# A change to a kernel

A Trainium2 kernel in raw Bass. Each change is traced through the code before it is run; then its result is given, and at the end why.

## The inputs

From the reference program:

~~~python
D_MODEL = 1024
BATCH = 1
SEQ = 256
DEPTH = 4
GRID_W = 64
CTX_LEN = 256
N_MIXERS = 3
N_LAYERS_A = (DEPTH + 2) // 3
N_LAYERS_B = (DEPTH + 1) // 3
N_LAYERS_C = DEPTH // 3
Q_BLOCK = 128
ROPE_BASE = 10000.0
NORM_EPS = 1e-6
FFN_HIDDEN = ((8 * D_MODEL + 3 * 256 - 1) // (3 * 256)) * 256
DA_HEAD_DIM = 64
DA_HEADS = D_MODEL // (2 * DA_HEAD_DIM)
DA_V_DIM = 2 * DA_HEAD_DIM
DA_SUBLN_EPS = 1e-5
RW_HEAD = 64
RW_HEADS = D_MODEL // RW_HEAD
RW_DECAY_LORA = 64
RW_AAA_LORA = 64
RW_GATE_LORA = 160
RW_GN_EPS = 64e-5
MLA_HEADS = 16
MLA_Q_LORA = 256
MLA_KV_LORA = 128
MLA_NOPE = 64
MLA_ROPE = 32
MLA_V = 64
kernel_name = 'hybrid_diffattn_rwkv7_mla_prefix_dit'
~~~

The reference program's inputs, by name, type and shape:

~~~text
x: float32 [1, 256, 1024]
c: float32 [1, 1024]
ctx: float32 [1, 256, 1024]
c_ctx: float32 [1024]
ada_w: float32 [4, 1024, 6144]
ada_b: float32 [4, 6144]
norm1_g: float32 [4, 1024]
norm2_g: float32 [4, 1024]
ffn_w1: float32 [4, 1024, 2816]
ffn_w3: float32 [4, 1024, 2816]
ffn_w2: float32 [4, 2816, 1024]
final_norm_g: float32 [1024]
da_wqkv: float32 [2, 1024, 3072]
da_lambda: float32 [2, 4, 64]
da_subln_g: float32 [2, 128]
da_wo: float32 [2, 1024, 1024]
rw_mu: float32 [1, 6, 1024]
rw_wrkv: float32 [1, 3, 1024, 1024]
rw_w0: float32 [1, 2, 1024]
rw_w1: float32 [1, 2, 1024, 64]
rw_w2: float32 [1, 2, 64, 1024]
rw_a0: float32 [1, 2, 1024]
rw_a1: float32 [1, 2, 1024, 64]
rw_a2: float32 [1, 2, 64, 1024]
rw_g1: float32 [1, 1024, 160]
rw_g2: float32 [1, 160, 1024]
rw_k_k: float32 [1, 1024]
rw_k_a: float32 [1, 1024]
rw_r_k: float32 [1, 16, 64]
rw_lnx_g: float32 [1, 1024]
rw_lnx_b: float32 [1, 1024]
rw_wo: float32 [1, 1024, 1024]
mla_wdown: float32 [1, 1024, 416]
mla_q_norm_g: float32 [1, 256]
mla_wuq: float32 [1, 256, 1536]
mla_kv_norm_g: float32 [1, 128]
mla_wukv: float32 [1, 128, 2048]
mla_wo: float32 [1, 1024, 1024]
~~~

## The kernel

This version passes the check below. Parts that the changes do not touch are left out, as marked.

~~~python
import math
from contextlib import ExitStack
import numpy as np
import concourse.bass as bass
from concourse import mybir
D, T, NL, DEPTH = 1024, 512, 256, 4
KT = D // 128
F = 2816
FT = F // 128
GRID_W = 64
LAYERS = ("da", "rw", "mla", "da")
NEXP = math.exp(-0.5)
# ... lines 13 to 51 left out
    for name, dim, lo, width in (("da", 64, 0, 128), ("mla", 32, 64, 96)):
# ... lines 53 to 75 left out
    def __init__(self, sem, names, primed=0):
        self.sem, self.names, self.primed, self.per = sem, {n: i for i, n in enumerate(names)}, primed, len(names)
        self.next = 0
    def at(self, name, round_):
        return (round_ + self.primed) * self.per + self.names[name] + 1
    def hit(self, name):
        assert self.names[name] == self.next % self.per, (name, self.next)
        self.next += 1
        return self.sem, 1
class Chain:
    def __init__(self, sem, eng):
        self.sem, self.eng, self.start, self.base, self.n = sem, eng, 0, 0, 0
    def link(self, ins):
        ins.then_inc(self.sem, 1)
        self.n += 1
    def wait(self):
        self.eng.wait_ge(self.sem, self.base + self.n)
    def loop(self, i, per):
        self.start += self.n
        self.per, self.n = per, 0
        self.base = self.start + i * per
    def end(self, times):
        assert self.n == self.per, (self.n, self.per)
        self.start += self.per * times
        self.base, self.n = self.start, 0
def hybrid_dit(nc, a, out, depth=DEPTH):
    fp32 = mybir.dt.float32
    u32 = mybir.dt.uint32
    ALU = mybir.AluOpType
    ACT = mybir.ActivationFunctionType
    AX = mybir.AxisListType.X
    ds = bass.ds
    with ExitStack() as ctx:
        def sb(name, shape):
            return ctx.enter_context(nc.sbuf_tensor(name, shape, fp32))
        def sem(name):
            return ctx.enter_context(nc.semaphore(name))
        XT = sb("XT", [128, KT, T])
        H = sb("H", [128, KT, T])
        BIG = sb("BIG", [128, 24, T])
        Y = sb("Y", [128, KT, T])
        RING = sb("RING", [128, 2, 2048])
        CST = sb("CST", [128, N_CONST])
        PV = sb("PV", [128, N_PARAM])
        RWP = sb("RWP", [128, 14, 8])
        MOD = sb("MOD", [128, DEPTH, 2, 48])
        GAIN = sb("GAIN", [128, DEPTH, 2, 2, 8])
        COND = sb("COND", [128, KT, 2])
        NLAM = sb("NLAM", [128, 2])
        GSUB = sb("GSUB", [128, 2])
        RSTD = sb("RSTD", [128, T])
        SCR = sb("SCR", [128, 19300])
        PS = ctx.enter_context(nc.psum_tensor("PS", [128, 8, 512], fp32))
        def sl(i):
            return slice(i, i + 1) if isinstance(i, int) else ds(i, 1)
        def scr(lo, *shape):
            n = int(np.prod(shape))
            v = SCR[:, lo:lo + n]
            if len(shape) == 2:
                v = v.rearrange("p (a b) -> p a b", a=shape[0])
            if len(shape) == 3:
                v = v.rearrange("p (a b c) -> p a b c", a=shape[0], b=shape[1])
            if len(shape) == 4:
                v = v.rearrange("p (a b c d) -> p a b c d", a=shape[0], b=shape[1], c=shape[2])
            return v
        def squares(q):
            return BIG[:, 0:8, :] if q % 2 else Y[:, :, :]
        def cst(name):
            lo, hi = CONST_COLS[name]
            return CST[:, lo:hi]
        def pv(name):
            lo, hi = PARAM_COLS[name]
            return PV[:, lo:hi]
        def eps(i):
            lo, _ = CONST_COLS["eps"]
            return CST[:, lo + i:lo + i + 1]
        ident, ones, heads = cst("ident"), cst("ones"), cst("heads")
        level = cst("level").rearrange("p (l t) -> p l t", l=LEVELS)
        ring = [RING[:, 0, :], RING[:, 1, :]]
        TOK = BIG[:, 0:8, :].rearrange("p a b -> p (a b)").rearrange("p (t c) -> p t c", t=4)
        PROWS = scr(0, 4, 128)
        LV = SCR[:, 512:1024]
# ... lines 158 to 164 stand in the diff
        VH = scr(1024, 4, 128)
        ROT = scr(1536, 2, NL)
        PR = scr(2048, 2, 2, T)
        WT = scr(4096, 2, 4, T)
        OS, SQ, RSB = scr(8192, T), scr(8704, T), scr(9216, T)
        MX, NM, SM, RC = scr(9728, 2, 2), scr(9732, 2, 2), scr(9736, 2, 2), scr(9740, 2, 2)
        KM = scr(9800, 2, T)
        QM = QK
        WQH, WKH = scr(10824, 2, 2, 96), scr(11208, 2, 64)
        DQ, DKV, CQ, CKV = scr(11336, 2, T), scr(12360, T), scr(12872, 2, T), scr(13896, T)
        RS2 = scr(14408, 2, T)
        DR = scr(15432, T)
        SQM = scr(15944, 3, T)
        SX = scr(0, KT, T)
        XS = [scr(4096, KT, T), scr(8192, KT, T)]
        SIGS = scr(0, 4, T)
        PA, RK = SIGS[:, 0:2, :], SIGS[:, 2, :]
        CUM, PI = scr(2048, 2, T), scr(3072, 2, T)
        KNORM = PI[:, 0, :]
        XXT, TT = Y[:, 0:4, :], Y[:, 4:8, :]
        XX = TT
        RHSB = TT[:, 0, 0:256].rearrange("p (z h d) -> p z h d", z=2, h=2)
        STQ = TT[:, 0, 256:384].rearrange("p (z d) -> p z d", z=2)
        UB = TT[:, 1, :].rearrange("p (z j h d) -> p z j h d", z=2, j=2, h=2)
        ST = TT[:, 2, :].rearrange("p (z j d) -> p z j d", z=2, j=2)
        YS, YC, YSQ, YRS = (TT[:, i, :] for i in range(4))
        AR = scr(4096, 2, 2, T)
        KB = scr(6144, 2, 2, T)
        KBT = scr(8192, 2, 2, 4, 128)
        Hf = H[:, :, :].rearrange("p a b -> p (a b)")
        KAR = [[Hf[:, (0 + h) * 1024:(1 + h) * 1024].rearrange("p (c x t) -> p c x t", c=4, x=2) for h in range(2)],
               [scr(10240 + h * 1024, 4, 2, 128) for h in range(2)]]
        BAR = [[Hf[:, (2 + h) * 1024:(3 + h) * 1024].rearrange("p (c x t) -> p c x t", c=4, x=2) for h in range(2)],
               [scr(12288 + h * 1024, 4, 2, 128) for h in range(2)]]
        VS, VC, KKN = scr(14336, 4, 128), scr(14848, T), scr(15872, T)
        W2S, A2S, G2S = scr(15360, 128), scr(15488, 128), scr(15616, 2, 128)
        TW, TA, TG = scr(16384, T), scr(16896, T), scr(17408, 2, T)
        BON = scr(18432, T)
        HT, QS, QQ = scr(18944, 2, 4), scr(18952, 2, 4), scr(18960, 2, 3)
        PN = scr(18968, 14)
        PF = scr(18984, 14)
        FREE = scr(19240, 32)
        setup_in, out_done = sem("setup_in"), sem("out_done")
        slot_in = [sem("slot0_in"), sem("slot1_in")]
        x_ready, setup_pe, setup_act, setup_dve = sem("x_ready"), sem("setup_pe"), sem("setup_act"), sem("setup_dve")
        lin_mm, lin_ev = sem("lin_mm"), sem("lin_ev")
        ada_mm, ada_ev, ada_dma, ada_tr, ada_mod = (sem("ada_mm"), sem("ada_ev"), sem("ada_dma"), sem("ada_tr"),
                                                    sem("ada_mod"))
        norm_act = Line(sem("norm_act"), [f"sq{k}" for k in range(KT)] + ["rs"])
        norm_pe = Line(sem("norm_pe"), ["ms"])
        norm_dve = Line(sem("norm_dve"), ["h"])
        up_pe = Line(sem("up_pe"), ["gate0", "gate1", "lin0", "lin1"])
        up_act = Line(sem("up_act"), ["e0", "e1"])
        up_dve = Line(sem("up_dve"), ["s0", "s1", "g0", "g1"], primed=1)
        down_mm = sem("down_unit_mm")
        da = []
        for nq in (4, 2):
            tag = f"da{nq}_"
            pe_names = ["rot", "s0", "s1", "tr0"] + (["s2"] if nq == 4 else []) + ["tr1", "pv_lat"] + \
                (["s3", "tr2", "tr3", "pv_ctx"] if nq == 4 else []) + ["ms"]
            act_names = ["p0", "p1", "wt0"] + (["p2", "wt1", "p3", "wt2", "wt3"] if nq == 4 else ["wt1"]) + \
                ["os", "sq", "rs"]
            dve_names = ["qk", "mx0", "mx1", "w0"] + (["mx2", "w1", "mx3", "w2", "w3"] if nq == 4 else ["w1"]) + ["y"]
            da.append((Line(sem(tag + "pool"), ["vs", "qk"]), Line(sem(tag + "pe"), pe_names, primed=1),
                       Line(sem(tag + "act"), act_names, primed=1), Line(sem(tag + "dve"), dve_names, primed=1)))
        rw_xs = Line(sem("rw_xs"), [f"xs{i}" for i in range(6)])
        rw_lora = sem("rw_lora_act")
        rw_tg = sem("rw_tg")
        rw_pool = Line(sem("rw_pool"), ["w", "v", "g"])
        units = [(z, h) for z in range(2) for h in range(2)]
        units = [(z, h) for z in range(2) for h in range(2)]
        fe_pe = Line(sem("fe_pe"), ["ss", "uw", "ua", "kbt0", "kbt1", "vt", "bon"], primed=1)
        fe_act = Line(sem("fe_act"), ["kk2", "sig", "kkr", "ex0", "ex1", "q", "eye", "kbt0", "kbt1", "vc"], primed=1)
        fe_dve = Line(sem("fe_dve"), ["ssr", "sig", "rk", "kb0", "kb1", "ar0", "ar1", "bo"], primed=1)
        pe_names = [f"sc{z}{h}{x}" for z, h in units for x in "KB"] + [f"X0{z}{h}" for z, h in units]
        dve_names, act_names = [], [f"X0{z}{h}" for z, h in units]
        for z, h in units:
            dve_names += [f"m{z}{h}K", f"m{z}{h}B", f"x{z}{h}"]
        for lv in range(1, LEVELS):
            for x in ["T"] + ["V"] * (lv >= 5) + ["X"] * (lv < LEVELS - 1):
# ... lines 245 to 269 left out
        primed = [up_dve, fe_pe, fe_act, fe_dve, rw_pe, rw_dve, rw_act, ml_pe, ml_act, ml_dve] + [x for s in da for x in s[1:]]
        rows = lambda w: w.rearrange("(k p) n -> p k n", p=128)
        def cols(w, width):
            nk = w.shape[0] // 128
            def load(eng, u, slot):
                dst = ring[slot][:, 0:nk * width].rearrange("p (k n) -> p k n", k=nk)
                return [eng.dma_start(dst, rows(w)[:, :, ds(u * width, width)])]
# ... lines 277 to 365 left out
        def _(sp):
# ... lines 367 to 393 left out
            for p in phases:
                if p.name.endswith("dn"):
                    l = int(p.name[0])
                    w2 = rows(a["ffn_w2"][l])
                    def load_dn(i, m, freed):
# ... lines 399 to 401 left out
                        sp.dma_start(dst, w2[:, lo:hi, ds((i * 2 + m // 3) * 256, 256)]).then_inc(slot_in[m % 2], 16)
# ... lines 403 to 427 left out
        def _(pe):
# ... lines 429 to 484 left out
            def diff_attention(l, inst):
                nq = 4 if inst == 0 else 2
                pool, me, act, dve = da[inst]
                with pe.Fori(0, 8) as n:
                    pe.wait_ge(act.sem, act.at("rs", n - 1))
                    for x in range(2):
                        last = mm(PS[:, 0, x * NL:(x + 1) * NL], cst("rot_da"), BIG[:, ds(n + 8 * x, 1), 0:NL],
# ... lines 492 to 797 left out
            def ffn(l, width):
                p = P[f"{l}up"]
                with pe.Fori(0, 11) as i:
                    for j in range(2):
                        wait_unit(pe, p, i, j)
                        w = ring[j].rearrange("p (k n) -> p k n", k=KT)
                        for half in range(2):
                            pe.wait_ge(up_dve.sem, up_dve.at(("s0", "s1", "g0", "g1")[2 * j + half], i + (11 * l - 1)))
# ... lines 806 to 810 left out
                pe.wait_ge(up_dve.sem, up_dve.at("g1", 11 * l + 10))
                with pe.Fori(0, 2) as i:
                    for m in range(6):
# ... lines 814 to 817 left out
                        for half in range(2):
# ... lines 819 to 821 left out
                            for k in range(lo, hi):
                                last = mm(PS[:, t, 0:width], w[:, k - lo, half * 128:(half + 1) * 128],
                                          BIG[:, k, 0:width], start=k == 0, stop=k == FT - 1)
                        last.then_inc(down_mm, 1)
            for l in range(depth):
# ... lines 827 to 845 left out
                channel_tiles(P[f"{l}o"], BIG[:, 8:16, :] if LAYERS[l] == "rw" else Y, width)
# ... lines 847 to 864 left out
        def _(act):
# ... lines 866 to 868 left out
            ac(SIG, PV[:, 0:16], ACT.Exp, scale=-1.0).then_inc(setup_act, 1)
            ac(LVE, LVS, ACT.Exp).then_inc(setup_act, 1)
            def rsqrt(dst, src, scale, e, hit):
                ch.link(ac(dst, src, ACT.Ln, scale=scale, bias=e))
                ch.wait()
                ac(dst, dst, ACT.Exp, scale=-0.5).then_inc(*hit)
# ... lines 875 to 880 left out
            def ada(l):
                if l:
                    act.wait_ge(ada_dma, 16 * l)
                with act.Fori(0, 12) as i:
                    for j in range(2):
                        act.wait_ge(ada_mm, i * 2 + (24 * l + j + 1))
                        ac(MODROW[:, ds(i * 512 + j * 256, 256)], PS[0:2, 5 + j, 0:256], ACT.Copy).then_inc(ada_ev, 1)
            def copy_channel(p, dst, width=T):
                with act.Fori(0, p.n // 2) as i:
                    for t in range(4):
                        act.wait_ge(lin_mm, i * 4 + (p.m0 + t + 1))
                        ac(dst[:, ds(i * 4 + t, 1), 0:width], PS[:, t, 0:width], ACT.Copy).then_inc(lin_ev, 1)
            def copy_token(p):
                with act.Fori(0, p.n // 2) as i:
                    for j in range(2):
                        for t in range(4):
                            act.wait_ge(lin_mm, i * 8 + (p.m0 + 4 * j + t + 1))
                            ac(VTOK[:, t, ds(i * 512 + j * 256, 256)], PS[:, t, 0:256], ACT.Copy).then_inc(lin_ev, 1)
            def probs(line, pe_, dve_, name, n, before, qt, b, scale):
# ... lines 900 to 902 left out
                for m in range(2):
                    last = ac(PR[:, qt % 2, m, keys], PS[:, b + m, keys], ACT.Exp, bias=NM[:, qt % 2, m:m + 1],
                              scale=scale, accum_out=SM[:, qt % 2, m:m + 1])
                last.then_inc(*line.hit(name))
            def diff_attention(inst):
# ... lines 908 to 910 left out
                with act.Fori(0, 8) as n:
                    ch.loop(n, 1)
# ... lines 913 to 940 left out
                    ch.end(8)
            def rwkv(l):
                copy_channel(P[f"{l}r"], BIG[:, 0:8, :])
                copy_channel(P[f"{l}k"], BIG[:, 8:16, :])
                copy_token(P[f"{l}v"])
                p = P[f"{l}lora_in"]
                for t, (dst, m, f, s) in enumerate(((TW, 128, ACT.Tanh, 1.0), (TA, 128, ACT.Copy, 1.0),
                                                    (TG[:, 0, :], 128, ACT.Exp, -1.0), (TG[:, 1, :], 32, ACT.Exp, -1.0))):
                    act.wait_ge(lin_mm, p.m0 + t + 1)
                    ac(dst[0:m], PS[0:m, t, :], f, scale=s).then_inc(lin_ev, 1)
                act.wait_ge(rw_tg, 2)
                def key_squares(n):
                    act.wait_ge(rw_pool.sem, rw_pool.at("w", n))
                    act.wait_ge(fe_dve.sem, fe_dve.at("ar1", n - 1))
                    ac(KKN, BIG[:, sl(n + 8), :], ACT.Square, scale=PN[:, 4:5]).then_inc(*fe_act.hit("kk2"))
                def hidden(n):
                    for i in range(4):
                        if i % 2 == 0:
                            act.wait_ge(fe_pe.sem, fe_pe.at(("uw", "ua")[i // 2], n))
                        last = ac(SIGS[:, i, :], PS[:, (1 + i) % 4, :], ACT.Tanh, scale=0.5, bias=PN[:, 8 + i:9 + i])
                    last.then_inc(*fe_act.hit("sig"))
                def key_norm(n):
                    act.wait_ge(fe_dve.sem, fe_dve.at("ssr", n))
                    ch.link(ac(KNORM, KNORM, ACT.Ln))
                    ch.wait()
                    ac(KNORM, KNORM, ACT.Exp, scale=-0.5).then_inc(*fe_act.hit("kkr"))
                def decays(n, z):
                    act.wait_ge(rw_cum.sem, rw_cum.at(f"c{z}", n))
                    ac(PI[:, z, :], CUM[:, z, :], ACT.Exp, scale=NEXP)
                    ac(CUM[:, z, :], CUM[:, z, :], ACT.Exp, scale=-NEXP)
                    ac(PA[:, z, :], PA[:, z, :], ACT.Exp, scale=-NEXP).then_inc(*fe_act.hit(f"ex{z}"))
                    if z:
                        ac(QS, HT, ACT.Exp, scale=-NEXP).then_inc(*fe_act.hit("q"))
                def keys(n):
                    act.wait_ge(rw_pe.sem, rw_pe.at("y3", n - 1))
                    ac(XXT.rearrange("p u (c t) -> p (u c) t", c=4), ident.unsqueeze(1).to_broadcast([128, 16, 128]), ACT.Copy
# ... lines 977 to 1001 left out
                            if lv in (3, 4):
                                decays(following, lv - 3)
                    for j in range(CHUNKS):
                        pe(f"r{j}1")
                        ac(RHSB[:, 1], PS[:, 5, 0:128].rearrange("p (h d) -> p h d", h=2), ACT.Copy).then_inc(*me.hit(f"r{j}"))
                        pe(f"u{j}1")
                        ac(UB[:, 1, j % 2], PS[:, 5, 0:128].rearrange("p (h d) -> p h d", h=2), ACT.Copy
                           ).then_inc(*me.hit(f"u{j}"))
                    pe("y3")
                    ac(YS, PS[:, 7, :], ACT.Copy).then_inc(*me.hit("ys"))
                    if following is not None:
                        keys(following)
                    dve("yc")
                    ac(YSQ, YC, ACT.Square).then_inc(*me.hit("ysq"))
                    if following is not None:
                        values(following)
                    pe("var")
                    rsqrt(YRS, PS[:, 6, :], 1.0 / 64, eps(2), me.hit("yrs"))
                key_squares(0)
                hidden(0)
                key_norm(0)
                decays(0, 0)
                decays(0, 1)
                keys(0)
                values(0)
                with act.Fori(0, 7) as n:
                    ch.loop(n, 2)
                    scans(n, n + 1)
                    ch.end(7)
                scans(7, None)
            def mla(l):
                p = P[f"{l}down"]
                for t, dst in enumerate((DQ[:, 0, :], DQ[:, 1, :], DKV, DR[64:96, :])):
                    act.wait_ge(lin_mm, p.m0 + t + 1)
                    src = PS[64:96, t, :] if t == 3 else PS[:, t, :]
                    ac(dst, src, ACT.Copy).then_inc(lin_ev, 1)
                act.wait_ge(lin_ev, p.t0 + 8)
                for i, src in enumerate((DQ[:, 0, :], DQ[:, 1, :], DKV)):
                    ac(SQM[:, i, :], src, ACT.Square).then_inc(*mla_act.hit(f"sq{i}"))
                act.wait_ge(mla_pe.sem, mla_pe.at("ms", 0))
                ch.link(ac(RS2[:, 0, :], PS[:, 4, :], ACT.Ln, scale=1.0 / 256, bias=eps(0)))
                ch.link(ac(RS2[:, 1, :], PS[:, 5, :], ACT.Ln, scale=1.0 / 128, bias=eps(0)))
                ch.wait()
                ac(RS2, RS2, ACT.Exp, scale=-0.5).then_inc(*mla_act.hit("rs"))
                me, pe_, dve = ml_act, ml_pe, ml_dve
                for hf in range(2):
                    for t in range(4):
                        act.wait_ge(mla_v_pe, 4 * hf + t + 1)
                        ac(VTOK[:, t, hf * 512:(hf + 1) * 512], PS[:, t, :], ACT.Copy).then_inc(mla_v_act, 1)
                    with act.Fori(4 * hf, 4 * hf + 4) as n:
                        act.wait_ge(pe_.sem, pe_.at("s3", n - 1))
                        for hh in range(2):
                            act.wait_ge(pe_.sem, pe_.at(f"q{hh}", n))
                            ac(QM[0:96, hh, :], PS[0:96, hh, :], ACT.Copy).then_inc(*me.hit(f"q{hh}"))
                        act.wait_ge(pe_.sem, pe_.at("k", n))
                        ac(KM[0:64], PS[0:64, 3:5, :], ACT.Copy).then_inc(*me.hit("k"))
                        def pr(qt):
                            before = (qt - 2, n) if qt >= 2 else (qt + 2, n - 1)
                            probs(me, pe_, dve, f"p{qt}", n, before, qt, 1 + 2 * (qt % 2), 96 ** -0.5)
                        def wt(qt):
                            kt = slice(0, 4) if qt < 2 else slice(2, 4)
                            act.wait_ge(pe_.sem, pe_.at(f"tr{qt}", n))
                            if qt % 2 == 0:
                                act.wait_ge(pe_.sem, pe_.at("pv_lat" if qt == 0 else "pv_ctx", n - 1))
                            for hh in range(2):
                                last = ac(WT[:, hh, kt, qt * 128:(qt + 1) * 128],
                                          PS[:, 5 + hh, :].rearrange("p (k q) -> p k q", k=4)[:, kt, :], ACT.Copy)
                            last.then_inc(*me.hit(f"wt{qt}"))
                        pr(0)
                        pr(1)
                        wt(0)
                        pr(2)
                        wt(1)
                        pr(3)
                        wt(2)
                        wt(3)
                        act.wait_ge(pe_.sem, pe_.at("pv_ctx", n))
                        ac(Y[:, ds(n, 1), :], PS[:, 7, :], ACT.Copy).then_inc(*me.hit("y"))
            def ffn(l, width):
                with act.Fori(0, 11) as i:
# ... lines 1082 to 1088 stand in the diff
                kind = LAYERS[l]
                if kind == "da":
                    copy_channel(P[f"{l}q"], BIG[:, 0:8, :], T if l == 0 else NL)
                    copy_channel(P[f"{l}k"], BIG[:, 8:16, :])
                    copy_token(P[f"{l}v"])
                    diff_attention(0 if l == 0 else 1)
                if kind == "rw":
                    rwkv(l)
                if kind == "mla":
                    mla(l)
                width = T if l < DEPTH - 1 else NL
                norm(2 * l + 1, width)
                ffn(l, width)
            norm(2 * depth, NL)
        @block.gpsimd
        def _(pool):
            copy, tt = nc.gpsimd.tensor_copy, nc.gpsimd.tensor_tensor
            ch = Chain(sem("pool_chain"), pool)
            def diff_attention(l, inst):
                nq = 4 if inst == 0 else 2
                me, pe_, act, dve = da[inst]
                pool.wait_ge(lin_ev, P[f"{l}v"].t0 + 20)
                with pool.Fori(0, 8) as n:
                    last_pe = "pv_ctx" if nq == 4 else "pv_lat"
                    pool.wait_ge(pe_.sem, pe_.at(last_pe, n - 1))
                    copy(VH, VTOK[:, :, ds(n * 128, 128)]).then_inc(*me.hit("vs"))
                    if nq == 4:
                        copy(QK[:, 0, NL:T], BIG[:, ds(n, 1), NL:T])
                    copy(QK[:, 1, NL:T], BIG[:, ds(n + 8, 1), NL:T])
                    tt(QK[:, 0, 0:NL], BIG[:, ds(n, 1), 0:NL], cst("cos_da"), ALU.mult)
                    tt(QK[:, 1, 0:NL], BIG[:, ds(n + 8, 1), 0:NL], cst("cos_da"), ALU.mult).then_inc(*me.hit("qk"))
            def rwkv(l):
                p = P[f"{l}lora_out"]
                wait_unit(pool, p, 0, 0)
                wait_unit(pool, p, 0, 1)
                pool.wait_ge(rw_tg, 2)
                with pool.Fori(0, 8) as n:
                    pool.wait_ge(fe_dve.sem, fe_dve.at("ar1", n - 1))
                    pool.wait_ge(fe_pe.sem, fe_pe.at("ua", n - 1))
                    copy(W2S, ring[0][:, ds(n * 128, 128)])
                    copy(A2S, ring[0][:, ds(n * 128 + D, 128)])
                    copy(PN, RWP[:, :, ds(n, 1)]).then_inc(*rw_pool.hit("w"))
                    pool.wait_ge(rw_pe.sem, rw_pe.at("y3", n - 1))
                    copy(VS, VTOK[:, :, ds(n * 128, 128)]).then_inc(*rw_pool.hit("v"))
                    pool.wait_ge(rw_dve.sem, rw_dve.at("y", n - 1))
                    copy(G2S[:, 0, :], ring[1][:, ds(n * 128, 128)])
                    copy(G2S[0:32, 1, :], ring[1][0:32, ds(n * 128 + D, 128)])
                    copy(PF, RWP[:, :, ds(n, 1)]).then_inc(*rw_pool.hit("g"))
            def mla(l):
                me = ml_pool
                for hf in range(2):
                    for j in range(2):
                        wait_unit(pool, P[f"{l}up{hf}"], 0, j)
                    pool.wait_ge(mla_v_act, 4 * hf + 4)
                    with pool.Fori(4 * hf, 4 * hf + 4) as n:
                        pool.wait_ge(ml_pe.sem, ml_pe.at("k", n - 1))
                        wq = ring[0][:, 0:1536].rearrange("p (k n) -> p k n", k=2)
                        for hh in range(2):
                            copy(WQH[:, hh], wq[:, :, ds(n * 192 + (hh * 96 - hf * 768), 96)])
                        for hh in range(2):
                            last = copy(WKH[:, hh], ring[1][:, ds(n * 256 + (hh * 128 - hf * 1024), 64)])
                        last.then_inc(*me.hit("w"))
                        pool.wait_ge(ml_pe.sem, ml_pe.at("pv_ctx", n - 1))
                        copy(VH, VTOK[:, :, ds(n * 128, 128)]).then_inc(*me.hit("v"))
            for l in range(depth):
                if LAYERS[l] == "da":
                    diff_attention(l, 0 if l == 0 else 1)
                if LAYERS[l] == "rw":
                    rwkv(l)
                if LAYERS[l] == "mla":
                    mla(l)
        @block.vector
        def _(dve):
            v = nc.vector
            ch = Chain(sem("dve_chain"), dve)
            for i, (s, count) in enumerate([(line.sem, line.per) for line in primed] + [(lin_ev, 4), (ada_ev, 2)]):
                v.memset(FREE[:, i:i + 1], 0.0).then_inc(s, count)
            dve.wait_ge(setup_in, 16 * N_SETUP)
            dve.wait_ge(setup_pe, 1)
            ch.link(v.tensor_copy(PV[:, :], PS[:, 4, 0:N_PARAM]))
            lv = LV.rearrange("p (g b c) -> p g b c", g=4, b=2)
            ch.link(v.tensor_tensor(LVP, lv[:, :, 0, :], lv[:, :, 1, :], ALU.mult))
            ch.wait()
            v.tensor_reduce(LVS, LVP, AX, ALU.add).then_inc(setup_dve, 1)
# ... lines 1173 to 1180 left out
            ch.link(v.tensor_scalar(RWP[:, 13:14, :], vec(5, 1), -1.0, 1.0, ALU.mult, ALU.add))
            dve.wait_ge(setup_act, 2)
            ch.link(v.tensor_scalar(SIG, SIG, 1.0, None, ALU.add))
# ... lines 1184 to 1188 left out
            ch.wait()
            for i, li in enumerate((0, 3)):
                ch.link(v.tensor_scalar(NLAM[:, i:i + 1], NLAM[:, i:i + 1], -LAM_INIT[li], None, ALU.add))
            ch.link(v.reciprocal(SIG, SIG))
            ch.wait()
            v.tensor_tensor(COND[:, :, :], PV[:, 0:16].rearrange("p (s k) -> p k s", s=2),
                            SIG.rearrange("p (s k) -> p k s", s=2), ALU.mult).then_inc(setup_dve, 1)
            def mod(l):
                dve.wait_ge(ada_tr, l + 1)
                lo = PARAM_COLS["ada_b01"][0] + 48 * l
                b = PV[:, lo:lo + 48].unsqueeze(1).to_broadcast([128, 2, 48])
                ch.link(v.tensor_tensor(MOD[:, l], PS[:, 7, 0:96].rearrange("p (s b) -> p s b", s=2), b, ALU.add))
                ch.wait()
                for which, (name, at) in enumerate((("norm1_g", 8), ("norm2_g", 32))):
                    g = pv(name)[:, 8 * l:8 * l + 8].unsqueeze(1).to_broadcast([128, 2, 8])
                    ch.link(v.scalar_tensor_tensor(GAIN[:, l, which], MOD[:, l, :, at:at + 8], 1.0, g, ALU.add, ALU.mult))
            def norm(q, width):
# ... lines 1206 to 1208 left out
                if q < 2 * depth:
# ... lines 1210 to 1212 left out
                    ch.wait()
                    for k in range(KT):
                        for s in range(width // NL):
                            seg = H[:, k, s * NL:(s + 1) * NL]
                            last = v.tensor_scalar(seg, seg, GAIN[:, l, which, s, k:k + 1],
                                                   MOD[:, l, s, 24 * which + k:24 * which + k + 1], ALU.mult, ALU.add)
                            if k < KT - 1 or s < width // NL - 1:
                                ch.link(last)
                else:
                    ch.wait()
# ... lines 1223 to 1228 left out
            def residual(src, l, gate, n, width):
                for s in range(width // NL):
                    c = slice(s * NL, (s + 1) * NL)
                    last = v.scalar_tensor_tensor(XT[:, ds(n, 1), c], src[:, c].unsqueeze(1), MOD[:, l, s, ds(n + gate, 1)],
                                                  XT[:, ds(n, 1), c], ALU.mult, ALU.add)
# ... lines 1234 to 1240 left out
            def maxes(line, pe_, qt, n, b, scale, before):
# ... lines 1242 to 1244 left out
                ch.wait()
                v.tensor_scalar(NM[:, qt % 2, :], MX[:, qt % 2, :], -scale, None, ALU.mult).then_inc(*line.hit(f"mx{qt}"))
            def diff_attention(l, inst):
# ... lines 1248 to 1250 left out
                with dve.Fori(0, 8) as n:
                    ch.loop(n, 13 if nq == 4 else 7)
                    dve.wait_ge(pe_.sem, pe_.at("rot", n))
                    sin = cst("sin_da").unsqueeze(1).to_broadcast([128, 2, NL])
                    ch.link(v.tensor_tensor(ROT, PS[:, 0, :].rearrange("p (x t) -> p x t", x=2), sin, ALU.mult))
                    ch.wait()
                    dve.wait_ge(pool.sem, pool.at("qk", n))
                    v.tensor_tensor(QK[:, :, 0:NL], QK[:, :, 0:NL], ROT, ALU.add).then_inc(*me.hit("qk"))
                    def mx(qt):
                        maxes(me, pe_, qt, n, 1 + 2 * (qt % 2), 64 ** -0.5, None)
                    def wgt(qt):
# ... lines 1262 to 1264 left out
                        ch.link(v.reciprocal(RC[:, b, :], SM[:, b, :]))
                        ch.wait()
                        ch.link(v.tensor_scalar(PR[:, b, 1, keys], PR[:, b, 1, keys], RC[:, b, 1:2], NLAM[:, inst:inst + 1],
                                                ALU.mult, ALU.mult))
                        ch.wait()
                        v.scalar_tensor_tensor(PR[:, b, 0, keys], PR[:, b, 0, keys], RC[:, b, 0:1], PR[:, b, 1, keys],
                                               ALU.mult, ALU.add).then_inc(*me.hit(f"w{qt}"))
# ... lines 1272 to 1282 left out
                    v.scalar_tensor_tensor(Y[:, ds(n, 1), 0:w], OS[:, 0:w].unsqueeze(1), GSUB[:, inst:inst + 1],
                                           RSB[:, 0:w].unsqueeze(1), ALU.mult, ALU.mult).then_inc(*me.hit("y"))
                    ch.end(8)
            def rwkv(l):
                dve.wait_ge(norm_dve.sem, norm_dve.at("h", 2 * l))
                for s in range(2):
                    lo, hi = s * NL, (s + 1) * NL
                    ch.link(v.tensor_tensor(SX[:, :, lo + 1:hi - 1], H[:, :, lo:hi - 2], H[:, :, lo + 2:hi], ALU.add))
                    ch.link(v.tensor_copy(SX[:, :, lo:lo + 1], H[:, :, lo + 1:lo + 2]))
                    ch.link(v.tensor_copy(SX[:, :, hi - 1:hi], H[:, :, hi - 2:hi - 1]))
                ch.wait()
                ch.link(v.scalar_tensor_tensor(SX, SX, 0.5, H[:, :, :], ALU.mult, ALU.subtract))
                ch.wait()
                mu = pv("rw_mu")
                free = {2: P[f"{l}r"].m0 + 8, 3: P[f"{l}k"].m0 + 8, 4: P[f"{l}v"].m0 + 16, 5: P[f"{l}lora_in"].m0 + 1}
                for i in range(6):
                    if i in free:
                        dve.wait_ge(lin_mm, free[i])
                    for k in range(KT):
                        last = v.scalar_tensor_tensor(XS[i % 2][:, k, :], SX[:, k, :], mu[:, 8 * i + k:8 * i + k + 1],
                                                      H[:, k, :], ALU.mult, ALU.add)
# ... lines 1304 to 1306 left out
                for x, m in ((0, 128), (1, 32)):
                    ch.link(v.tensor_scalar(TG[0:m, x, :], TG[0:m, x, :], 1.0, None, ALU.add))
                ch.wait()
                ch.link(v.reciprocal(TG[:, 0, :], TG[:, 0, :]))
                v.reciprocal(TG[0:32, 1, :], TG[0:32, 1, :]).then_inc(rw_tg, 1)
# ... lines 1312 to 1316 left out
                four = lambda x: x.unsqueeze(1).to_broadcast([128, 4, 128])
                by_chunk = lambda x: x.rearrange("p (c t) -> p c t", c=4)
                one = lambda x: x.unsqueeze(1)
                def fe(name, n):
                    dve.wait_ge(fe_dve.sem, fe_dve.at(name, n))
                def feature(part, n):
                    R, K = BIG[:, sl(n), :], BIG[:, sl(n + 8), :]
# ... lines 1324 to 1326 left out
                    if part == 1:
                        dve.wait_ge(fe_act.sem, fe_act.at("sig", n))
                        v.tensor_scalar(SIGS, SIGS, 0.5, 0.5, ALU.mult, ALU.add).then_inc(*fe_dve.hit("sig"))
                    if part == 2:
                        fe("sig", n)
                        ch.link(v.tensor_scalar(KB[:, :, 0, :], SIGS[:, 2:4, :], PN[:, 5:6], PN[:, 13:14], ALU.mult, ALU.add))
                        dve.wait_ge(fe_act.sem, fe_act.at("kkr", n))
                        ch.link(v.scalar_tensor_tensor(one(KKN), K, PN[:, 4:5], one(KNORM), ALU.mult, ALU.mult))
                        ch.wait()
                        ch.link(v.tensor_tensor(KB[:, :, 1, :], SIGS[:, 2:4, :], one(KKN).to_broadcast([128, 2, T]), ALU.mult))
                    if part == 3:
                        ch.wait()
                        ch.link(v.tensor_tensor(KB[:, :, 0, :], KB[:, :, 0, :], K.to_broadcast([128, 2, T]), ALU.mult))
                        ch.wait()
                        ch.link(v.tensor_tensor(RK, KB[:, 0, 0, :], KB[:, 1, 0, :], ALU.add))
                        ch.wait()
                        v.scalar_tensor_tensor(one(RK), one(RK), PN[:, 6:7], R, ALU.mult, ALU.mult).then_inc(*fe_dve.hit("rk"))
                    if part in (4, 5):
# ... lines 1345 to 1347 left out
                        ch.link(v.tensor_tensor_scan(back(cum), cst("restart"), back(SIGS[:, z, :]), 0.0, ALU.mult, ALU.add))
                        ch.wait()
                        end = 0 if z else 127
                        ch.link(v.tensor_scalar(HT[:, z, :].unsqueeze(2), by_chunk(cum)[:, :, end:end + 1], 0.5, None,
                                                ALU.mult))
                        ch.wait()
                        v.tensor_tensor(by_chunk(cum), by_chunk(cum), HT[:, z, :].unsqueeze(2).to_broadcast([128, 4, 128]),
# ... lines 1355 to 1363 left out
                    if part in (8, 9):
                        z = part - 8
                        dve.wait_ge(rw_pe.sem, rw_pe.at("y3", n - 1))
                        ch.link(v.tensor_tensor(AR[:, z, 1, :].unsqueeze(1), one(CUM[:, z, :]), R, ALU.mult))
# ... lines 1368 to 1378 left out
                def scans(n, following):
# ... lines 1380 to 1386 left out
                    lv0 = lm[:, 0, :].bitcast(u32).unsqueeze(1).to_broadcast([128, 4, 128])
                    for i, (z, h) in enumerate(units):
                        mask = cst(f"causal{z}").rearrange("p (x t) -> p x t", x=2).unsqueeze(1).to_broadcast(
# ... lines 1390 to 1403 left out
                    for lv in range(1, LEVELS):
# ... lines 1405 to 1412 left out
                        for i, (z, h) in enumerate(units):
# ... lines 1414 to 1416 left out
                            else:
                                pe(f"X{lv}{z}{h}" if lv == 5 else f"V{lv}{z}{h}")
                                mine(f"V{lv - 1}{z}{h}")
                                new = v.tensor_tensor(XXT[:, i, :], PS[:, i, :], XXT[:, i, :], ALU.add)
                            new.then_inc(*me.hit(f"V{lv}{z}{h}"))
                    v.memset(ST, 0.0).then_inc(*me.hit("S"))
                    for j in range(CHUNKS):
# ... lines 1424 to 1436 left out
                        if st:
                            ch.wait()
                            for z in range(2):
                                pe(f"st{j}{z}")
                                for h in range(2):
                                    r = slice(64 * h, 64 * h + 64)
                                    last = v.scalar_tensor_tensor(ST[r, z, (j + 1) % 2, r], PS[r, 4 + z, 0:64],
                                                                  QQ[r, z, j:j + 1], STQ[r, z], ALU.mult, ALU.add)
                                last.then_inc(*me.hit(f"st{j}{z}"))
                    if following is not None:
                        feature(8, following)
                    act("ys")
                    pe("mean")
                    v.scalar_tensor_tensor(YC, PS[:, 6, :], -1.0 / 64, YS, ALU.mult, ALU.add).then_inc(*me.hit("yc"))
                    if following is not None:
                        feature(9, following)
                    act("yrs")
                    mine("yc")
                    ch.link(v.scalar_tensor_tensor(YC, YC, PF[:, 7:8], YRS, ALU.mult, ALU.mult))
                    ch.wait()
                    ch.link(v.scalar_tensor_tensor(YC, YC, PF[:, 12:13], BON, ALU.add, ALU.add))
                    ch.wait()
                    pe("gate")
                    v.tensor_tensor(BIG[:, sl(n + 8), :], one(YC), one(PS[:, 5, :]), ALU.mult).then_inc(*me.hit("y"))
                    if following is not None:
                        feature(10, following)
                for part in range(11):
                    feature(part, 0)
                with dve.Fori(0, 7) as n:
                    ch.loop(n, RW_LINKS)
                    scans(n, n + 1)
                    ch.end(7)
                scans(7, None)
            def mla(l):
                p = P[f"{l}down"]
                dve.wait_ge(mla_act.sem, mla_act.at("rs", 0))
                g = pv("mla_q_norm_g")
                for x in range(2):
                    ch.link(v.scalar_tensor_tensor(CQ[:, x, :], DQ[:, x, :], g[:, x:x + 1], RS2[:, 0, :], ALU.mult, ALU.mult))
                v.scalar_tensor_tensor(CKV, DKV, pv("mla_kv_norm_g"), RS2[:, 1, :], ALU.mult, ALU.mult
                                       ).then_inc(*mla_dve.hit("c"))
                dve.wait_ge(mla_pe.sem, mla_pe.at("rot", 0))
                r = slice(64, 96)
                ch.link(v.tensor_tensor(KM[r, 1, 0:NL], DR[r, 0:NL], cst("cos_mla")[r], ALU.mult))
                ch.link(v.tensor_tensor(KM[r, 0, 0:NL], PS[r, 6, 0:NL], cst("sin_mla")[r], ALU.mult))
                for hh in range(2):
                    ch.link(v.tensor_copy(KM[r, hh, NL:T], DR[r, NL:T]))
                ch.wait()
                ch.link(v.tensor_tensor(KM[r, 0, 0:NL], KM[r, 0, 0:NL], KM[r, 1, 0:NL], ALU.add))
                ch.wait()
                v.tensor_copy(KM[r, 1, 0:NL], KM[r, 0, 0:NL]).then_inc(*mla_dve.hit("kr"))
                me, pe_, act = ml_dve, ml_pe, ml_act
                r = slice(0, 96)
                for hf in range(2):
                    with dve.Fori(4 * hf, 4 * hf + 4) as i:
                        n = i
                        ch.loop(n - 4 * hf, 10)
                        two = lambda x: x[r].unsqueeze(1).to_broadcast([96, 2, NL])
                        dve.wait_ge(pe_.sem, pe_.at("rot", n))
                        ch.link(v.tensor_tensor(ROT[r], PS[r, 2, :].rearrange("p (x t) -> p x t", x=2), two(cst("sin_mla")),
                                                ALU.mult))
                        ch.link(v.tensor_tensor(QM[r, :, 0:NL], QM[r, :, 0:NL], two(cst("cos_mla")), ALU.mult))
                        ch.wait()
                        v.tensor_tensor(QM[r, :, 0:NL], QM[r, :, 0:NL], ROT[r], ALU.add).then_inc(*me.hit("qk"))
                        def mx(qt):
                            maxes(me, pe_, qt, n, 1 + 2 * (qt % 2), 96 ** -0.5, None)
                        def wgt(qt):
                            keys = slice(0, T) if qt < 2 else slice(NL, T)
                            b = qt % 2
                            dve.wait_ge(act.sem, act.at(f"p{qt}", n))
                            ch.link(v.reciprocal(RC[:, b, :], SM[:, b, :]))
                            ch.wait()
                            w = T if qt < 2 else NL
                            v.tensor_tensor(PR[:, b, :, keys], PR[:, b, :, keys],
                                            RC[:, b, :].unsqueeze(2).to_broadcast([128, 2, w]), ALU.mult
                                            ).then_inc(*me.hit(f"w{qt}"))
                        mx(0)
                        mx(1)
                        wgt(0)
                        mx(2)
                        wgt(1)
                        mx(3)
                        wgt(2)
                        wgt(3)
                        ch.end(4)
            def ffn(l, width):
# ... lines 1523 to 1543 stand in the diff
                        residual(PS[:, t, :], l, 40, i * 4 + t, width).then_inc(lin_ev, 1)
            for l in range(depth):
                norm(2 * l, T)
                kind = LAYERS[l]
                if kind == "da":
                    diff_attention(l, 0 if l == 0 else 1)
                if kind == "rw":
                    rwkv(l)
                if kind == "mla":
                    mla(l)
                width = T if l < DEPTH - 1 else NL
                mixer_out(l, width)
                norm(2 * l + 1, width)
                ffn(l, width)
            norm(2 * depth, NL)
            for t in range(2):
                dve.wait_ge(norm_pe.sem, norm_pe.at("ms", 2 * depth) + t + 1)
                v.tensor_copy(TOK[:, t, :], PS[:, 2 * t:2 * t + 2, :].rearrange("p b c -> p (b c)")
                              ).then_inc(norm_dve.sem, 1)
INS = ("x", "c", "ctx", "c_ctx", "ada_w", "ada_b", "norm1_g", "norm2_g", "ffn_w1", "ffn_w3", "ffn_w2", "final_norm_g",
       "da_wqkv", "da_lambda", "da_subln_g", "da_wo", "rw_mu", "rw_wrkv", "rw_w0", "rw_w1", "rw_w2", "rw_a0", "rw_a1",
       "rw_a2", "rw_g1", "rw_g2", "rw_k_k", "rw_k_a", "rw_r_k", "rw_lnx_g", "rw_lnx_b", "rw_wo", "mla_wdown",
       "mla_q_norm_g", "mla_wuq", "mla_kv_norm_g", "mla_wukv", "mla_wo")
def kernel(**inputs):
    import concourse.bacc as bacc
    from concourse.bass_utils import run_bass_kernel_spmd
    nc = bacc.Bacc("TRN2", target_bir_lowering=False, num_devices=1)
    arrays = {name: np.ascontiguousarray(inputs[name]) for name in INS}
    arrays["const"] = constants()
    aps = {name: nc.dram_tensor(f"in_{name}", x.shape, mybir.dt.from_np(x.dtype), kind="ExternalInput").ap()
           for name, x in arrays.items()}
    out = nc.dram_tensor("out_0", (1, NL, D), mybir.dt.float32, kind="ExternalOutput").ap()
    hybrid_dit(nc, aps, out)
    r = run_bass_kernel_spmd(nc, [{f"in_{name}": x for name, x in arrays.items()}], core_ids=[0])
    return r.results[0]["out_0"]
~~~

## The check

Each version is built for the chip and then run in the instruction-level simulator with its race detector on. The run must end, and the outputs must be finite and agree with the reference within bounds. A version can fail by a data race, a semaphore race, a deadlock, NaN or inf, wrong values, a read of memory that it has not written, or a refusal by the build. The simulator fills memory that was never written with NaN and refuses most reads of bytes that still belong to an earlier tile.

## Change 1, to the kernel above

~~~diff
--- before.py
+++ after.py
@@ -158,7 +158,7 @@
         LVP, LVS, LVE = scr(1024, 4, 64), scr(1280, 4), scr(1284, 4)
         SIG = scr(1288, 16)
         MODROW, MODR2 = SCR[0:2, 0:6144], SCR[0:96, 6144:6272]
-        EXPB = scr(0, 2, T)
+        TANH = scr(0, 2, T)
         SILU = scr(1024, 2, T)
         VTOK = BIG[:, 16:24, :].rearrange("p a b -> p (a b)").rearrange("p (t c) -> p t c", t=4)
         QK = scr(0, 2, T)
@@ -1082,7 +1082,7 @@
                     for j in range(2):
                         act.wait_ge(up_pe.sem, up_pe.at(f"gate{j}", i + 11 * l))
                         act.wait_ge(up_dve.sem, up_dve.at(f"s{j}", i + (11 * l - 1)))
-                        ac(EXPB[:, j, 0:width], PS[:, j, 0:width], ACT.Exp, scale=-1.0).then_inc(*up_act.hit(f"e{j}"))
+                        ac(TANH[:, j, 0:width], PS[:, j, 0:width], ACT.Tanh, scale=0.5).then_inc(*up_act.hit(f"e{j}"))
             for l in range(depth):
                 norm(2 * l, T)
                 ada(l)
@@ -1523,21 +1523,17 @@
                 p = P[f"{l}dn"]
                 with dve.Fori(0, 11) as i:
                     g = i + 11 * l
-                    ch.loop(i, 4)
                     for j in range(2):
                         dve.wait_ge(up_act.sem, up_act.at(f"e{j}", g))
-                        e = EXPB[:, j, 0:width]
-                        ch.link(v.tensor_scalar(e, e, 1.0, None, ALU.add))
-                        ch.wait()
-                        ch.link(v.reciprocal(e, e))
-                        ch.wait()
-                        v.tensor_tensor(SILU[:, j, 0:width], PS[:, j, 0:width], e, ALU.mult).then_inc(*up_dve.hit(f"s{j}"))
+                        dve.wait_ge(up_dve.sem, up_dve.at(f"g{j}", g - 1))
+                        v.scalar_tensor_tensor(SILU[:, j, 0:width], TANH[:, j, 0:width], 1.0, PS[:, j, 0:width],
+                                               ALU.add, ALU.mult).then_inc(*up_dve.hit(f"s{j}"))
                     dve.wait_ge(up_dve.sem, up_dve.at("s1", g))
                     for j in range(2):
                         dve.wait_ge(up_pe.sem, up_pe.at(f"lin{j}", g))
-                        v.tensor_tensor(BIG[:, ds(i * 2 + j, 1), 0:width], PS[:, 2 + j, 0:width].unsqueeze(1),
-                                        SILU[:, j, 0:width].unsqueeze(1), ALU.mult).then_inc(*up_dve.hit(f"g{j}"))
-                    ch.end(11)
+                        v.scalar_tensor_tensor(BIG[:, ds(i * 2 + j, 1), 0:width], PS[:, 2 + j, 0:width].unsqueeze(1), 0.5,
+                                               SILU[:, j, 0:width].unsqueeze(1), ALU.mult, ALU.mult
+                                               ).then_inc(*up_dve.hit(f"g{j}"))
                 with dve.Fori(0, 2) as i:
                     for t in range(4):
                         dve.wait_ge(down_mm, i * 6 + (12 * l + 3 * (t // 2) + 3))
~~~

### Trace

1. Hunks in order.
 - Hunk 1 renames the view `EXPB` to `TANH`, still `scr(0, 2, T)`, columns 0 to 1023 of `SCR`.
 - Hunk 2 (ScalarE `ffn`) turns `ACT.Exp, scale=-1.0` into `ACT.Tanh, scale=0.5`. Source is PSUM bank j, destination `TANH[:, j]`, increment still `up_act` `e{j}`.
 - Hunk 3 (VectorE `ffn`) removes `ch.loop(i, 4)`, two links, two chain waits and `ch.end(11)`. It adds a wait on `up_dve` `g{j}` of round g-1, makes the `s{j}` write one `scalar_tensor_tensor`, and makes the `g{j}` write another with factor 0.5.

2. Name and extent. `TANH` has 2*512 = 1024 columns and `SILU = scr(1024, 2, T)` begins at 1024, so they do not overlap. The printed uses of `EXPB` are exactly the ones replaced. Left-out lines cannot be searched for another, so the verdict rests on the printed ones.

3. Arithmetic. `s{j}` gives `(TANH + 1.0) * PS[j]`, that is (tanh(x/2)+1)·x. `g{j}` gives `(PS[2+j] * 0.5) * SILU`, so the product is lin · x · (1+tanh(x/2))/2. Since (1+tanh(x/2))/2 is sigmoid(x), this is silu(x)·lin, as before. At x = -20 the sum 1+tanh rounds to about 0 where the true value is 2e-9; the absolute error is of fp32 rounding size. Tanh also stays bounded where exp(-x) could grow. The values hold.

4. Activation function. Is Tanh available with what surrounds it? `hidden` and the lora stage of the passing kernel already use `ACT.Tanh`. The Trainium skill's ScalarE page lists tanh in `exp_and_others` and says that the compiler back end puts a load before an activation that needs one. Budget for tanh is 4 ULP, tighter than exp. Closed.

5. Operand legality. For `s{j}`: in0 is SBUF `TANH[:, j, 0:width]`, in1 is PSUM `PS[:, j, 0:width]`, output SBUF, all [128, width]. The Trainium skill's PSUM page allows VectorE one tensor input from PSUM, and there is one. For `g{j}`: in0 is `PS[:, 2 + j, 0:width].unsqueeze(1)`, in1 is `SILU[...].unsqueeze(1)`, output `BIG[:, ds(i * 2 + j, 1), 0:width]`, all [128, 1, width]. Again one PSUM input. All are fp32 and start at partition 0. With width 256 in the last layer the three widths agree.

6. Semaphore counts of `up_dve`. Its names are s0, s1, g0, g1 with `primed=1`, so `at(name, r) = (r+1)*4 + index + 1`. The opening memsets prime it to 4.
 - g = 0, j = 0: wait on g0 of round -1 is 0*4+3 = 3, met by 4. `s0` raises it to 5.
 - j = 1: wait is 4, met. `s1` raises it to 6.
 - The wait `at("s1", 0)` is 6; then g0 to 7 and g1 to 8.
 - g = 1: waits 7 and 8; s0 to 9, s1 to 10, and the s1 wait is 10.
 - g = 5: waits 23 and 24; the s1 wait is 26; the trip ends at 28.
 - g = 10: waits 43 and 44; the trip ends at 48. PE's `up_dve.at("g1", 10)` is 11*4+4 = 48.
 - Layer 1, i = 0, g = 11: waits 47 and 48, already reached.
 Each wait asks only for earlier instructions of its own queue, so it cannot block for ever. The hits remain in the order s0, s1, g0, g1, so the assertion in `Line.hit` holds.

7. Can the j = 1 wait for 4g+4 be met by another increment? At that moment `g1` of round g-1 and `s0` of round g may both be outstanding. Both come from VectorE, whose queue the Trainium skill's tensor page calls strict FIFO. It does not spell out completion order for VectorE increments. With increments in queue order, `g1` is the (4g+4)th and `s0` the (4g+5)th. PE's waits on s0, s1, g0 and g1 count this single-engine line in the same way. No second engine raises `up_dve` after priming. No different-engine increment can satisfy the value.

8. `SILU` reuse inside the loop. `g{j}` of trip g-1 reads `SILU[:, j]`; `s{j}` of trip g overwrites it. The removed chain waits had stood between them. The new line `dve.wait_ge(up_dve.sem, up_dve.at(f"g{j}", g - 1))` names precisely that reader. In the other direction, `g0` and `g1` read after `at("s1", g)`, which counts both writes; the fused op's result is therefore visible. This matters because the DRAIN does not make a same-engine read safe, and the wait is retained.

9. `TANH` reuse. ScalarE waits `up_dve.at(f"s{j}", i + (11 * l - 1))` before writing, and `s{j}` is the sole VectorE reader of that half. VectorE waits `up_act.at(f"e{j}", g)` before reading. The in-place add and reciprocal are gone, so no VectorE write of this area remains. For j = 1, g = 0 the ScalarE wait is 2, primed; for g = 1 it is 6, which is after s1 of trip 0. Closed both ways.

10. PSUM. Gate bank j is read by ScalarE, then by VectorE after `e{j}`. PE rewrites bank 0 or 1 only after s0 or s1, and bank 2 or 3 only after g0 or g1, per `("s0", "s1", "g0", "g1")[2 * j + half]`. Each increment sits on the last reader of its bank. ScalarE reads bank 1 while VectorE reads bank 0: different banks, so no collision. The final read moved nowhere.

11. Chain bookkeeping. Before, the loop advanced `start` by n and later by 4*11. Now nothing links inside, so the semaphore does not rise and `n` simply carries the earlier links. `wait` uses `base + n`. Suppose start = base = 100 and n = 20: the next norm's links continue at 121, and its wait after five more is 125. A later `ch.loop` does `self.start += self.n`, giving 125, with base 125 + i*per. The count stays exact. `residual` in the down loop returns an instruction incremented by `lin_ev`, with no printed chain link.

12. What else did the removed chain waits order? They made VectorE see earlier links finish. At a layer's first trip, `SILU` columns 1024 to 2047 overlay `VH` and `ROT`, or rwkv scratch. VectorE still waits for `e0`, which follows PE's gate matmul, which consumes H after the norm. The mixer's output path has been drained before that norm. PE's exact wait on H lies in left-out lines, but no wait of PE or ScalarE changes. After the loop, VectorE enters the down stage on `down_mm`, which PE raises only after `at("g1", 11 * l + 10)`, so all `BIG`, `SILU` and `TANH` accesses are complete before later scratch users. The removal loses no needed edge in the printed code.

13. Forecast. No step found a fault. The riskiest new access is the fused write of `SILU[:, j]` over the previous trip's reader, closed by the added `g{j}`, g-1 wait. Remaining doubt concerns only left-out uses of the old name. The version is expected to pass.

Verdict before the run: it passes the check (chance of passing: 92 in 100).

### Result

The version passed the check.

## Why change 1 passed

A near version failed with a data race:

~~~text
RaceCondition: Single-core race (core 0)
WRITE(SCR) without proper synchronization with prior op READ(SCR) which is DVE instruction #296, but this WRITE is only synchronized with DVE instructions through #295.
Prior Instruction I-7050 : DVE TensorScalarPtr out=[dt.float32@BIG_set:R[DVE_tmp_7048][[12288, 128], [1, 512]]] in=[dt.float32@PS_set+1024:[[4096, 128], [1, 512]], 0.5, dt.float32@SCR_set+1024:[[19300, 128], [1, 512]]] op0=AluOpType.mult reverse0=False op1=AluOpType.mult reverse1=False apply_transpose=False is_tensor_scalar_addr=False is_scalar_tensor_tensor=True is_tensor_tensor_scan=False negate_second_output=False  update:S[up_dve]++1
[cut]
~~~

From that version to this one:

~~~diff
--- before.py
+++ after.py
@@ -1526,4 +1526,5 @@
                     for j in range(2):
                         dve.wait_ge(up_act.sem, up_act.at(f"e{j}", g))
+                        dve.wait_ge(up_dve.sem, up_dve.at(f"g{j}", g - 1))
                         v.scalar_tensor_tensor(SILU[:, j, 0:width], TANH[:, j, 0:width], 1.0, PS[:, j, 0:width],
                                                ALU.add, ALU.mult).then_inc(*up_dve.hit(f"s{j}"))
~~~

The weak place is `SILU[:, j]`, which one trip's `g{j}` reads and the next trip's `s{j}` overwrites on the same engine. Before the change, `ch.link` and `ch.wait` stood ahead of the `s{j}` write: the links were issued after the previous trip's `g{j}`, so waiting for them also covered that read. The fused form removes those waits.

`e{j}` does not replace them. ScalarE and PE, before trip g's gate work, wait only on `s{j}` among the `up_dve` events of trip g-1, and VectorE's last wait on `up_dve` in that trip is `at("s1", g - 1)`. All of these stop short of `g0`.

The near version's message shows that gap. The prior read takes `PS_set+1024` (bank 2) and `SCR_set+1024` (`SILU[:, 0]`) with factor 0.5, so it is `g0`, instruction #296; the write is ordered only through #295, which by queue order is `s1`. The writer is likely the next trip's `s0`; the message does not print it.

`dve.wait_ge(up_dve.sem, up_dve.at(f"g{j}", g - 1))` names that reader. The deciding rule, in the message, is that same-engine issue order alone does not order the write after the read; the vector skill page gives the related rule for a read after a write.

On a chip. No chip run of this version is shown, and a pass in the simulator leaves that open.

The trace in hindsight. The forecast was right. Step 8 decided it: it names the `SILU` reader, the chain waits that had protected it and the new wait that replaces them. The counts in steps 6, 7 and 9 recompute correctly.

Step 3 is false in one number: "the sum 1+tanh rounds to about 0 where the true value is 2e-9". At x = -20 the sum is 1+tanh(-10), about 4.1e-9; 2e-9 is its half, the sigmoid. The conclusion is unaffected.

Steps 2 and 12 rested partly on left-out lines: other uses of `EXPB`, and PE's wait on `H`. The pass settles both for the simulator.

To carry over. When fusing operations removes chained waits in a loop, check which earlier reader those waits also covered, and whether a remaining wait names the previous trip's last read of each buffer that is overwritten.
